# A change to a kernel

A Trainium2 kernel in Tile for eight cores. Each change is traced through the code before it is run; then its result is given, and at the end why.

## The inputs

From the reference program:

~~~python
D_MODEL = 1024
BATCH = 1
SEQ = 4096
DEPTH = 1
MIX_WIDTH = D_MODEL
GLA_HEADS = 4
GLA_WIDTH = MIX_WIDTH // 2
GLA_DV = GLA_WIDTH // GLA_HEADS
GLA_DK = GLA_DV // 2
GLA_QK = GLA_HEADS * GLA_DK
GLA_GATE_RANK = 16
GLA_GATE_NORM = 16.0
GDN_HEADS = 4
GDN_WIDTH = MIX_WIDTH - GLA_WIDTH
GDN_DK = GDN_WIDTH // GDN_HEADS
GDN_DV = GDN_DK
CONV_WIDTH = 4
CHUNK = 64
LN_EPS = 1e-5
RMS_EPS = 1e-6
ALPHA = (2.0 * DEPTH) ** 0.25
BETA_INIT = (8.0 * DEPTH) ** -0.25
IN_SIZES = (
    GLA_QK,
    GLA_QK,
    GLA_WIDTH,
    GLA_GATE_RANK,
    GLA_WIDTH,
    3 * GDN_WIDTH,
    GDN_HEADS,
    GDN_HEADS,
    GDN_WIDTH,
)
IN_COLS = sum(IN_SIZES)
kernel_name = 'hymba_gla_gdn_deepnorm_adaln'
_first_inputs = setup_float32
_narrow_inputs = setup_float32
~~~

The reference program's inputs, by name, type and shape, before any split over the cores:

~~~text
x: bfloat16 [1, 4096, 1024]
c: bfloat16 [1, 1024]
w_ada: bfloat16 [1, 1024, 3072]
b_ada: bfloat16 [1, 3072]
w_in: bfloat16 [1, 1024, 3608]
gla_w_gate_up: bfloat16 [1, 16, 256]
gla_b_gate: bfloat16 [1, 256]
gla_norm_w: bfloat16 [1, 128]
gdn_conv_w: bfloat16 [1, 4, 1536]
gdn_a_log: bfloat16 [1, 4]
gdn_dt_bias: bfloat16 [1, 4]
gdn_norm_w: bfloat16 [1, 128]
w_out: bfloat16 [1, 1024, 1024]
ln_w: bfloat16 [1, 1024]
ln_b: bfloat16 [1, 1024]
~~~

## The kernel

This version passes the check below. Parts that the changes do not touch are left out, as marked.

~~~python
import numpy as np
import ml_dtypes
from concourse import bass, mybir
from concourse.libnrt import PhysicalAddress, get_dma_mask_from_physical, logical_to_physical_core_id
from concourse.kernels.custom_comms.mesh import tile_mesh_allgather_device, tile_mesh_alltoall_device
BF = mybir.dt.bfloat16
F32 = mybir.dt.float32
AF = mybir.ActivationFunctionType
OP = mybir.AluOpType
GROUPS = [list(range(8))]
ALPHA = 2.0 ** 0.25
MESH = ("core_a", "core_b", "hbm")
LEVELS = (2, 4, 8, 16, 32, 64)
def input_shard_spec():
    return {"w_ada": (None, None, MESH), "b_ada": (None, MESH)}
def _const_table():
    r = np.arange(128)
    p, f = r[:, None], r[None, :]
    eye = (p == f).astype(np.float32)
    cols = [
        ("I", eye),
        ("TRI", (p <= f).astype(np.float32)),
# ... lines 23 to 41 left out
def kernel(tc, ins, outs):
# ... lines 43 to 53 left out
    with es:
        cpool = es.enter_context(tc.sbuf_pool(name="consts", bufs=1))
        wpool = es.enter_context(tc.sbuf_pool(name="weights", bufs=1))
        hp = es.enter_context(tc.sbuf_pool(name="half", bufs=1))
        dp = es.enter_context(tc.sbuf_pool(name="dbl", bufs=2))
        psA = es.enter_context(tc.psum_pool(name="psA", bufs=3))
        drp = es.enter_context(tc.tile_pool(name="drp", bufs=1, space=bass.MemoryType.DRAM))
# ... lines 61 to 63 left out
        def pa(shape=(128, 512), dt=F32):
            cnt[0] += 1
            return psA.tile(list(shape), dt, name=f"pa{cnt[0]}", tag="mm")
        def pb(shape=(128, 512), dt=F32):
            cnt[0] += 1
            return psB.tile(list(shape), dt, name=f"pb{cnt[0]}", tag="mx")
        def pc_(shape=(128, 512), dt=F32):
            cnt[0] += 1
            return psC.tile(list(shape), dt, name=f"pc{cnt[0]}", tag="mc")
        mm = nc.tensor.matmul
        act = nc.scalar.activation
        V = nc.vector
        G = nc.gpsimd
        I32 = mybir.dt.int32
        def bc(ap2, n):
            return ap2.unsqueeze(1).broadcast_to([128, n, ap2.shape[1]])
        def sb(x):
            return x.unsqueeze(2).broadcast_to([128, 4, 128])
        tiny = cpool.tile([128, 128], BF, name="tiny")
        V.memset(tiny[:], 0.0)
        ct = cpool.tile([128, table.shape[1]], BF, name="ct")
# ... lines 85 to 88 left out
        wada = hp.tile([128, 8, 384], BF, name="wada", tag="scr")
        nc.sync.dma_start(out=wada[:, 0:4], in_=ins["w_ada"][0, 0:512].rearrange("(k p) n -> p k n", p=128))
        nc.sync.dma_start(out=wada[:, 4:8], in_=ins["w_ada"][0, 512:1024].rearrange("(k p) n -> p k n", p=128))
        nw = cpool.tile([128, 2], BF, name="nw")
        def C(n):
            o, w = offs[n]
            return ct[:, o : o + w]
        I = C("I")
        halo = hp.tile([128, 1024], BF, name="halo", tag="attT0")
        G.memset(halo[:], 0.0)
        xs = []
        def load_x(h):
            xt = cpool.tile([128, 2, 1024], BF, name=f"xt{h}")
            xs.append(xt)
            base = pid_sp * 256 + h * 2048
            nc.sync.dma_start(
                out=xt[:], in_=ins["x"][0, bass.ds(base, 256), :].rearrange("(t p) n -> p t n", p=128)
            )
        flag = cpool.tile([128, 1], F32, name="flag")
# ... lines 108 to 113 left out
        def wload(name, a, n):
            t = wpool.tile([128, 8, n], BF, name=name, tag=name)
            nc.sync.dma_start(out=t[:], in_=win[:, :, a : a + n])
            return t
        w_k = wload("w_k", 2064, 512)
        nc.sync.dma_start(out=ct[:, 128:], in_=table_d[:, 128:])
        wsm = wpool.tile([128, 8, 128], BF, name="wsm")
# ... lines 121 to 123 left out
        gup = wpool.tile([128, 256], BF, name="gup")
# ... lines 125 to 127 left out
        hd = cpool.tile([128, 8], BF, name="hd")
# ... lines 129 to 131 left out
        w_vv = wload("w_vv", 2576, 512)
        w_qkv = [w_q, w_k, w_vv]
        w_gqk = wload("w_gqk", 0, 512)
# ... lines 135 to 138 left out
        w_og = wpool.tile([128, 2, 8, 512], BF, name="w_og", tag="w_og")
        nc.sync.dma_start(out=w_og[:, 0], in_=win[:, :, 1040:1552])
        nc.sync.dma_start(out=w_og[:, 1], in_=win[:, :, 3096:3608])
        wo = wpool.tile([128, 8, 1024], BF, name="wout")
# ... lines 143 to 145 left out
        tinyT = cpool.tile([128, 64], F32, name="tinyT")
        V.tensor_copy(out=tinyT[:], in_=ptn[:, 0:64])
        c_sb = cpool.tile([128, 8], BF, name="c_sb")
        V.tensor_copy(out=c_sb[:], in_=ptn[:, 0:8])
# ... lines 150 to 155 left out
        mod_m = cpool.tile([128, 3], F32, name="mod_m")
        V.tensor_tensor(out=mod_m[:], in0=pm[:, 0:3], in1=tinyT[:, 8:11], op=OP.add)
        mod = cpool.tile([128, 8, 3], F32, name="mod")
        tile_mesh_allgather_device(tc, mod[:], mod_m[:], "R p f -> S p R f", replica_groups=GROUPS)
        dg = wpool.tile([128, 12, 4, 128], BF, name="dg", tag="dg")
        def diag(cs):
            for c in cs:
                for j in range(4):
                    V.tensor_scalar(out=dg[:, c, j, :], in0=I, scalar1=convf[:, j, c : c + 1], scalar2=None, op0=OP.mult)
        nwh = cpool.tile([128, 2], F32, name="nwh")
        V.tensor_scalar(out=nwh[:], in0=nw[:], scalar1=0.5, scalar2=None, op0=OP.mult)
        n1 = {}
        for s in LEVELS[:-1]:
            n1[s] = wpool.tile([128, 8, 128], BF, name=f"n1_{s}")
            G.tensor_copy(out=n1[s][:], in_=bc(I, 8))
        n1[64] = wpool.tile([128, 8, 64], BF, name="n1_64")
        sbd = wpool.tile([128, 2, 2, 2, 128], BF, name="sbd")
        G.memset(sbd[:], 0.0)
        qbd = wpool.tile([128, 2, 2, 256], BF, name="qbd")
        G.memset(qbd[:], 0.0)
        nexpa = cpool.tile([128, 4], F32, name="nexpa")
        act(nexpa[:], hd[:, 0:4], AF.Exp)
        V.tensor_scalar(out=nexpa[:], in0=nexpa[:], scalar1=-1.0, scalar2=None, op0=OP.mult)
        modf = mod[:].rearrange("p r t -> p (r t)")
        sc1 = cpool.tile([128, 8], F32, name="sc1")
        V.tensor_scalar(out=sc1[:], in0=modf[:, 8:16], scalar1=1.0, scalar2=None, op0=OP.add)
        shf = modf[:, 0:8]
        def scale_wout():
            gcol = cpool.tile([128, 8], BF, name="gcol")
            V.tensor_scalar(out=gcol[:], in0=modf[:, 16:24], scalar1=1.0, scalar2=1.0 / ALPHA, op0=OP.add, op1=OP.mult)
            grep_ = hp.tile([128, 1024], BF, name="grep", tag="sil0")
# ... lines 187 to 196 left out
        mhalf = hp.tile([128, 1], F32, name="mhalf")
        G.memset(mhalf[:], -0.5)
        def rsqrt(dst, x, shape):
            G.tensor_tensor(out=dst, in0=x, in1=mhalf[:, 0:1].broadcast_to([128] + list(shape)) if len(shape) == 1 else mhalf[:, 0:1].unsqueeze(1).broadcast_to([128] + list(shape)), op=OP.pow)
        st = [dict(), dict()]
        hTs = [hp.tile([128, 8, 260], BF, name=f"hT{h}") for h in range(2)]
        qkvT = hp.tile([128, 12, 256], BF, name="qkvT")
        glaqk = hp.tile([128, 2, 2, 256], BF, name="glaqk")
        def h_transpose(h):
# ... lines 206 to 218 left out
            if h == 0:
# ... lines 220 to 222 left out
                hh = cpool.tile([128, 8, 8], F32, name="hh")
# ... lines 224 to 229 left out
        def qkv_part(h, order):
            hT = hTs[h]
            pend = []
            def conv(c, r0, r1):
# ... lines 234 to 238 left out
                th = dp.tile([128, 2, 256], BF, name=f"th{h}_{c}", tag="th")
# ... lines 240 to 242 left out
                if c < 8:
                    sq = hp.tile([128, 2, 256], BF, name=f"sq{h}_{c}", tag=f"sq{c}")
                    G.tensor_tensor(out=sq[:], in0=qkvT[:, c : c + 2, :], in1=qkvT[:, c : c + 2, :], op=OP.mult)
                    st[h][f"sq{c}"] = sq
            for c in order:
                raws = []
                for e in range(2):
# ... lines 250 to 254 left out
                    raw = dp.tile([128, 260], BF, name=f"raw{h}_{c + e}", tag=f"raw{e}")
# ... lines 256 to 264 left out
        def gqk(h):
            S, hT = st[h], hTs[h]
            for i, o in ((1, 256), (0, 0)):
                pt = pa((128, 2, 256))
                for g in range(2):
                    for k in range(8):
                        mm(pt[:, g, :], lhsT=w_gqk[:, k, o + g * 128 : o + (g + 1) * 128], rhs=hT[:, k, 4:260],
                           start=(k == 0), stop=(k == 7))
                    if g == 0:
                        yield
                act(glaqk[:, i], pt[:], AF.Copy)
                yield
        def vproj(h):
            S, hT = st[h], hTs[h]
            if h == 0:
                vt = hp.tile([128, 2, 512], BF, name="vt0")[:]
            else:
                dgl = wpool.tile([128, 12, 4, 128], BF, name="dgl", tag="dg")[:].rearrange("p a b c -> p (a b c)")
# ... lines 283 to 293 left out
        def ogproj(h):
            S, hT = st[h], hTs[h]
            if h == 0:
                sil = hp.tile([128, 2, 2, 512], BF, name="sil0", tag="sil0")[:]
            else:
                sil = late["ln"][:, 0:4, :].rearrange("p (a b) n -> p a b n", a=2)
            S["sil"] = sil
            for t in range(2):
                for e in range(2):
                    w = w_og[:, e]
                    po = pa()
                    for k in range(8):
                        mm(po[:], lhsT=hT[:, k, 4 + t * 128 : 4 + (t + 1) * 128], rhs=w[:, k, :], start=(k == 0), stop=(k == 7))
                        if k in (1, 3, 5):
                            yield
                    th = dp.tile([128, 512], BF, name=f"tg{h}_{e}_{t}", tag="th")
                    act(th[:], po[:], AF.Tanh, scale=0.5)
                    V.scalar_tensor_tensor(out=sil[:, t, e, :], in0=th[:], scalar=1.0, in1=po[:], op0=OP.add, op1=OP.mult)
                    yield
        def small_gates(h):
# ... lines 314 to 317 left out
            smT = hp.tile([128, 256], BF, name=f"smT{h}", tag="smT")
# ... lines 319 to 326 left out
            scr = hp.tile([128, 6160], BF, name=f"scr{h}", tag="scr")
            pos = [0]
            def carve(shape, dt):
                n = int(np.prod(shape)) * (2 if dt == F32 else 1)
                ap = scr[:, pos[0] : pos[0] + n]
                pos[0] += n
                assert pos[0] <= 6160
                if dt == F32:
                    ap = ap.bitcast(F32)
                if len(shape) > 1:
                    names = "abcd"[: len(shape)]
                    ap = ap.rearrange("p (" + " ".join(names) + ") -> p " + " ".join(names),
                                      **{k: v for k, v in zip(names, shape)})
                return ap
# ... lines 341 to 347 left out
            GT = carve([2, 4, 128], BF)
            S["GT"] = GT
            S["az"] = scr[:, 0:512].rearrange("p (a b c) -> p a b c", a=2, b=2)
            xa = dp.tile([128, 2, 4], F32, name=f"xa{h}", tag="xa")
            V.tensor_tensor(out=xa[:], in0=pab[:, :, 0:4], in1=bc(hd[:, 4:8], 2), op=OP.add)
            tb = dp.tile([128, 2, 4], F32, name=f"tb{h}", tag="tb")
# ... lines 354 to 359 left out
            sp = dp.tile([128, 8], F32, name=f"sp{h}", tag="sp")
            V.scalar_tensor_tensor(out=sp[:], in0=xa[:].rearrange("p t h -> p (t h)"), scalar=0.0, in1=az[:, 512:520],
                                   op0=OP.max, op1=OP.add)
            gb = dp.tile([128, 2, 4], BF, name=f"gb{h}", tag="gb")
            V.tensor_tensor(out=gb[:], in0=sp[:].rearrange("p (t h) -> p t h", t=2), in1=bc(nexpa[:], 2), op=OP.mult)
            gf = gb[:].rearrange("p t h -> p (t h)")
            gf32 = dp.tile([128, 8], F32, name=f"gf32{h}", tag="gf32")
# ... lines 367 to 369 left out
            be = dp.tile([128, 2, 4], F32, name=f"be{h}", tag="be")
# ... lines 371 to 382 left out
            ed = dp.tile([128, 3, 2, 4], F32, name=f"ed{h}", tag="ed")
# ... lines 384 to 386 left out
            for t in range(2):
# ... lines 388 to 391 left out
                L = hp.tile([128, 4, 128], BF, name=f"L{h}{t}", tag=f"L{t}")
# ... lines 393 to 395 left out
            for t in range(2):
# ... lines 397 to 399 left out
                LT = hp.tile([128, 4, 128], BF, name=f"LT{h}{t}", tag=f"LT{t}")
# ... lines 401 to 404 left out
                Et = hp.tile([128, 4, 128], BF, name=f"E{h}{t}", tag=f"E{t}")
# ... lines 406 to 412 left out
            def fl(t):
                return t.rearrange("p g t -> p (g t)")
# ... lines 415 to 418 left out
            dec = hp.tile([128, 2, 2], F32, name=f"dec{h}", tag=f"dec{h}")
# ... lines 420 to 422 left out
        def gla_local(h):
            S = st[h]
# ... lines 425 to 430 left out
            if h == 0:
                attT = hp.tile([128, 1024], BF, name="attT0", tag="attT0")[:].rearrange("p (a b c) -> p a b c", a=2, b=4)
                qb = hp.tile([128, 2, 256], BF, name="qb0")[:]
                upd = hp.tile([128, 2, 2, 128], BF, name="upd0")[:]
# ... lines 435 to 466 left out
            EX = hp.tile([128, 8, 228], BF, name=f"EX{h}", tag="EX")
            S["EX"] = EX
            dd = dp.tile([128, 2], F32, name=f"dd{h}", tag="dd")
# ... lines 470 to 479 left out
        GX = hp.tile([128, 2, 8, 128], BF, name="GX")
        Z = hp.tile([128, 8, 128], BF, name="Z")[:]
        mix0 = hp.tile([128, 8192], BF, name="mix0", tag="mix0")
        RHS = mix0[:, 0:2048].rearrange("p (a b c) -> p a b c", a=2, b=4)
        qE = hp.tile([128, 2, 4, 128], BF, name="qE")
        GA, X = GX[:, 0], GX[:, 1]
        def split(tl, s, par):
            return tl.rearrange("p q (b e s) -> p q b e s", e=2, s=s)[:, :, :, par, :]
        def slots(h):
            S = st[h]
            S["slot0"] = wpool.tile([128, 8, 512], BF, name="slot0", tag="w_q")[:].rearrange("p a b -> p (a b)")
            S["slot1"] = wpool.tile([128, 8, 512], BF, name="slot1", tag="w_k")[:].rearrange("p a b -> p (a b)")
        def gdn_local(h):
            S = st[h]
            ed, be = S["ed"], S["be"]
            if h == 0:
                KQ = mix0[:, 2048:4096].rearrange("p (a b c) -> p a b c", a=2, b=4)
                UW = mix0[:, 4096:6144].rearrange("p (a b c) -> p a b c", a=2, b=4)
                MTQ = mix0[:, 6144:8192].rearrange("p (a b c) -> p a b c", a=2, b=4)
            else:
                sl0, sl1 = S["slot0"], S["slot1"]
                KQ = sl0[:, 0:2048].rearrange("p (a b c) -> p a b c", a=2, b=4)
                UW = sl0[:, 2048:4096].rearrange("p (a b c) -> p a b c", a=2, b=4)
                MTQ = sl1[:, 0:2048].rearrange("p (a b c) -> p a b c", a=2, b=4)
            if h == 0:
                BM = hp.tile([128, 4, 256], BF, name="BM0")[:]
            else:
                BM = S["dgl"][:, 1024:2048].rearrange("p (a b) -> p a b", a=4)
            B0, M0 = BM[:, :, 0:128], BM[:, :, 128:256]
            MT, QpT = MTQ[:, :, :, 0:128], MTQ[:, :, :, 128:256]
            S["KQ"], S["UW"], S["MT"], S["QpT"], S["B0"] = KQ, UW, MT, QpT, B0
            pss = pb((128, 2, 8))
            for c in (4, 6):
                for e in range(2):
# ... lines 514 to 516 left out
            ssk = dp.tile([128, 2, 4], F32, name=f"ssk{h}", tag="ssk")
            V.tensor_scalar(out=ssk[:], in0=pss[:, :, 4:8], scalar1=4e-6, scalar2=None, op0=OP.add)
            rk2 = dp.tile([128, 2, 4], F32, name=f"rk2{h}", tag="rk2")
            V.reciprocal(out=rk2[:], in_=ssk[:])
            brk2 = dp.tile([128, 2, 4], F32, name=f"brk2{h}", tag="brk2")
            V.tensor_tensor(out=brk2[:], in0=be[:], in1=rk2[:], op=OP.mult)
            nb = dp.tile([128, 2, 4], F32, name=f"nb{h}", tag="nb")
            V.tensor_scalar(out=nb[:], in0=brk2[:], scalar1=-1.0, scalar2=None, op0=OP.mult)
            for t in range(2):
                ts = slice(t * 128, (t + 1) * 128)
                pA = pb((128, 4, 128))
                for hh in range(4):
                    mm(pA[:, hh, :], lhsT=qkvT[:, 4 + hh, ts], rhs=qkvT[:, 4 + hh, ts], start=True, stop=True)
                L = S["L"][t]
                for hh in range(4):
                    V.scalar_tensor_tensor(out=L[:, hh, :], in0=pA[:, hh, :], scalar=nb[:, t, hh : hh + 1], in1=L[:, hh, :],
                                           op0=OP.mult, op1=OP.mult)
                V.tensor_tensor(out=GA[:, 4 * t : 4 * t + 4, :], in0=L[:], in1=bc(I, 4), op=OP.add)
                G.tensor_tensor(out=X[:, 4 * t : 4 * t + 4, :], in0=GA[:, 4 * t : 4 * t + 4, :], in1=bc(C("X1M"), 4), op=OP.mult)
                yield
            c2 = dp.tile([128, 2, 4], F32, name=f"c2{h}", tag="c2")
            V.tensor_tensor(out=c2[:], in0=nb[:], in1=ed[:, 0], op=OP.mult)
            for p in range(8):
                G.tensor_scalar(out=S["L"][p // 4][:, p % 4, :], in0=I, scalar1=ed[:, 1, p // 4, p % 4 : p % 4 + 1],
                                scalar2=None, op0=OP.mult)
            for t in range(2):
                pz1 = pb((128, 4, 128), BF)
                for p in range(4):
                    nc.tensor.transpose(out=pz1[:, p, :], in_=GA[:, 4 * t + p, :], identity=I)
                V.tensor_tensor(out=Z[:, 4 * t : 4 * t + 4, :], in0=pz1[:], in1=bc(C("Z1M"), 4), op=OP.mult)
                yield
            def side():
                for t in range(2):
                    ts = slice(t * 128, (t + 1) * 128)
                    pk = pb((128, 4, 128), BF)
                    for c in range(4):
                        nc.tensor.transpose(out=pk[:, c, :], in_=qkvT[:, 4 + c, ts], identity=I)
                    V.tensor_tensor(out=RHS[:, t, :, 128:256], in0=pk[:], in1=sb(c2[:, t, :]), op=OP.mult)
                    for hh in range(4):
                        act(KQ[:, t, hh, 0:128], pk[:, hh, :], AF.Copy, scale=ed[:, 2, t, hh : hh + 1])
                    yield
                for t in range(2):
                    ts = slice(t * 128, (t + 1) * 128)
                    pQ = pb((128, 4, 128))
                    for hh in range(4):
                        mm(pQ[:, hh, :], lhsT=qkvT[:, 4 + hh, ts], rhs=qkvT[:, hh, ts], start=True, stop=True)
                    V.tensor_tensor(out=KQ[:, t, :, 128:256], in0=pQ[:], in1=S["LT"][t][:], op=OP.mult)
                    G.tensor_tensor(out=qE[:, t], in0=qkvT[:, 0:4, ts], in1=S["E"][t][:], op=OP.mult)
                    yield
                pss = pb((128, 2, 4))
                for c in (0, 2):
                    for e in range(2):
# ... lines 569 to 571 left out
                epsq = hp.tile([128, 2, 4], F32, name=f"epsq{h}")
                V.tensor_scalar(out=epsq[:], in0=pss[:], scalar1=4e-6, scalar2=1e-6 * 128, op0=OP.add, op1=OP.mult)
                S["epsq"] = epsq
                rk = dp.tile([128, 2, 4], F32, name=f"rk{h}", tag="rk")
                rsqrt(rk[:], ssk[:], (2, 4))
                c1 = dp.tile([128, 2, 4], F32, name=f"c1{h}", tag="c1")
                V.scalar_tensor_tensor(out=c1[:], in0=be[:], scalar=0.5, in1=rk[:], op0=OP.mult, op1=OP.mult)
                yield
                for t in range(2):
                    ts = slice(t * 128, (t + 1) * 128)
                    pv = pb((128, 4, 128), BF)
                    for c in range(4):
                        nc.tensor.transpose(out=pv[:, c, :], in_=qkvT[:, 8 + c, ts], identity=I)
                    V.tensor_tensor(out=RHS[:, t, :, 0:128], in0=pv[:], in1=sb(c1[:, t, :]), op=OP.mult)
                    yield
            sd = side()
            for s in LEVELS:
# ... lines 589 to 591 left out
                def odd(q0, q1):
                    return n1[s][:, q0:q1, :].unsqueeze(2) if last else split(n1[s][:], s, 1)[:, q0:q1]
                for t in range(2):
                    p1 = pb((128, 4, 64))
                    for p in range(4):
                        mm(p1[:, p, :], lhsT=GA[:, 4 * t + p, :], rhs=split(Z, s, 1)[:, 4 * t + p], start=True, stop=True)
                    V.tensor_tensor(out=odd(4 * t, 4 * t + 4), in0=p1[:].rearrange("p q (b s) -> p q b s", s=s), in1=lm, op=OP.mult)
                yield
                next(sd, None)
                for t in range(2):
                    p3 = pb((128, 4, 64))
                    for p in range(4):
                        q = 4 * t + p
                        mm(p3[:, p, :], lhsT=X[:, q, :], rhs=odd(q, q + 1)[:, 0], start=True, stop=True)
                    act(split(Z, s, 1)[:, 4 * t : 4 * t + 4], p3[:].rearrange("p q (b s) -> p q b s", s=s), AF.Copy)
                    if not last:
                        p2 = pb((128, 4, 64))
                        for p in range(4):
                            q = 4 * t + p
                            mm(p2[:, p, :], lhsT=n1[s][:, q, :], rhs=split(X, s, 0)[:, q], start=True, stop=True)
                        act(split(X, s, 0)[:, 4 * t : 4 * t + 4], p2[:].rearrange("p q (b s) -> p q b s", s=s), AF.Copy)
                yield
                next(sd, None)
            for _ in sd:
                pass
            for t in range(2):
                for q in range(2):
                    pu = pb((128, 2, 256))
                    for e in range(2):
                        hh = 2 * q + e
                        mm(pu[:, e, :], lhsT=Z[:, 4 * t + hh, :], rhs=RHS[:, t, hh, :], start=True, stop=True)
                    act(UW[:, t, 2 * q : 2 * q + 2, :], pu[:], AF.Copy)
                yield
            def evac(q, o, i):
                if q == 0:
                    act(o, i, AF.Copy)
                else:
                    V.tensor_copy(out=o, in_=i)
            for q in range(2):
                pbm = pb((128, 2, 256))
                for e in range(2):
                    hh = 2 * q + e
                    mm(pbm[:, e, :], lhsT=KQ[:, 0, hh, 0:128], rhs=UW[:, 0, hh, :], start=True, stop=False)
                    mm(pbm[:, e, 128:256], lhsT=I, rhs=S["L"][0][:, hh, :], start=False, stop=True)
                evac(q, BM[:, 2 * q : 2 * q + 2, :], pbm[:])
            yield
            for t in (1, 0):
                for q in range(2):
                    pmq = pb((128, 2, 256))
                    for e in range(2):
                        hh = 2 * q + e
                        mm(pmq[:, e, :], lhsT=UW[:, t, hh, 128:256], rhs=KQ[:, t, hh, :], start=True, stop=False)
                        mm(pmq[:, e, 0:128], lhsT=I, rhs=S["L"][t][:, hh, :], start=False, stop=False)
                        mm(pmq[:, e, 128:256], lhsT=I, rhs=qE[:, t, hh, :], start=False, stop=True)
                    evac(q, MTQ[:, t, 2 * q : 2 * q + 2, :], pmq[:])
                yield
            EX = S["EX"]
            for q in range(2):
                pc = pb((128, 2, 256))
                for e in range(2):
                    hh = 2 * q + e
                    mm(pc[:, e, 0:128], lhsT=MT[:, 1, hh, :], rhs=B0[:, hh, :], start=True, stop=False)
                    mm(pc[:, e, 0:128], lhsT=KQ[:, 1, hh, 0:128], rhs=UW[:, 1, hh, 0:128], start=False, stop=True)
                    mm(pc[:, e, 128:256], lhsT=M0[:, hh, :], rhs=MT[:, 1, hh, :], start=True, stop=True)
                ex = EX[:, 4 * q : 4 * q + 4, :].rearrange("p (e j) f -> p e j f", e=2)
                for e in range(2):
                    act(ex[:, e, :, 0:128], bc(pc[:, e, 128:256], 2), AF.Copy)
                V.tensor_copy(out=ex[:, :, :, 128:192], in_=pc[:, :, 0:128].rearrange("p e (j c) -> p e j c", j=2))
            yield
        def exchange(h):
            S = st[h]
            EV = hp.tile([128, 8, 228], BF, name=f"EV{h}", tag="EV")
            S["EV"] = EV
            tile_mesh_alltoall_device(tc, EV[:], S["EX"][:], "R p S f -> S p R f", replica_groups=GROUPS)
        ST = [hp.tile([128, 9, 96], BF, name=f"ST{h}") for h in range(2)]
        V.memset(ST[0][:, 0, :], 0.0)
        def chain(h):
            S = st[h]
            EV, T = S["EV"], ST[h]
            if h == 1:
                V.tensor_copy(out=T[:, 0, :], in_=ST[0][:, 8, :])
            dcol = hp.tile([128, 8], F32, name=f"dc{h}", tag="dcol")
            V.tensor_copy(out=dcol[:], in_=EV[:, :, 224])
            for c in range(8):
                if c == 7:
                    back(h)
                    if h == 1:
                        break
                pS = pb((128, 64))
                mm(pS[:], lhsT=EV[:, c, 0:128], rhs=T[:, c, 0:64], start=True, stop=True)
                V.tensor_tensor(out=T[:, c + 1, 0:64], in0=pS[:], in1=EV[:, c, 128:192], op=OP.add)
                V.scalar_tensor_tensor(out=T[:, c + 1, 64:96], in0=T[:, c, 64:96], scalar=dcol[:, c : c + 1],
                                       in1=EV[:, c, 192:224], op0=OP.mult, op1=OP.add)
                yield
        def back(h):
            S = st[h]
            BK = hp.tile([128, 8, 96], BF, name=f"BK{h}", tag="BK")
            S["BK"] = BK
            tile_mesh_alltoall_device(tc, BK[:], ST[h][:, 0:8, :], "R p S f -> S p R f", replica_groups=GROUPS)
        def states(h):
            S = st[h]
            BK = S["BK"]
            S["S0"] = [BK[:, 2 * hh : 2 * hh + 2, 0:64] for hh in range(4)]
            S1 = hp.tile([128, 2, 256], BF, name=f"S1{h}", tag="sq4")[:].rearrange("p a b -> p (a b)").rearrange("p (a b) -> p a b", a=4)
            S["S1"] = [S1[:, hh, :] for hh in range(4)]
            p1 = pb((128, 4, 128))
            for hh in range(4):
                mm(p1[:, hh, :], lhsT=S["MT"][:, 0, hh, :], rhs=S["S0"][hh], start=True, stop=True)
            V.tensor_tensor(out=S1, in0=p1[:], in1=S["B0"], op=OP.add)
            for g2 in range(2):
                sl = slice(64 * g2, 64 * g2 + 64)
                bk = BK[sl, :, 64:96].rearrange("p (g i) f -> p g i f", g=2)
                act(sbd[sl, 0, :, g2, :].rearrange("p g (i f) -> p g i f", i=4), bk, AF.Copy)
                for g in range(2):
                    V.scalar_tensor_tensor(out=sbd[sl, 1, g, g2, :].rearrange("p (i f) -> p i f", i=4), in0=bk[:, g],
                                           scalar=S["dec"][sl, 0, g : g + 1],
                                           in1=S["upd"][sl, 0, g, :].rearrange("p (i f) -> p i f", i=4),
                                           op0=OP.mult, op1=OP.add)
        def outputs(h, lead):
            S = st[h]
            states(h)
            yield
            if h == 1:
                oscs = [st[1]["dgl"][:, 2048:6144],
                        wpool.tile([128, 8, 512], BF, name="osc11", tag="w_vv")[:].rearrange("p a b -> p (a b)")]
            else:
                oscs = [wpool.tile([128, 8, 512], BF, name=f"osc{h}{t}", tag=("w_vv", "w_gqk")[t])[:].rearrange("p a b -> p (a b)")
                        for t in range(2)]
            def tile(t):
                osc = oscs[t]
                px, py_, pz_ = ((pc_, pa, pa), (pb, pb, pc_), (pb, pb, pa), (pc_, pb, pc_))[2 * h + t]
                pd = px((128, 4, 128))
                for hh in range(4):
                    mm(pd[:, hh, :], lhsT=S["KQ"][:, t, hh, 128:256], rhs=S["UW"][:, t, hh, 0:128], start=True, stop=False)
                    mm(pd[:, hh, :], lhsT=S["QpT"][:, t, hh, :], rhs=S[f"S{t}"][hh], start=False, stop=True)
                ss = dp.tile([128, 8], F32, name=f"ss{h}{t}", tag="ss")
                junk = dp.tile([128, 128], BF, name=f"jk{h}{t}", tag="junk")
                for hh in range(4):
                    act(junk[:], pd[:, hh, :], AF.Square, accum_out=ss[:, 4 + hh : 5 + hh])
                yield
                pg = px((128, 4, 128))
                for g in range(2):
                    mm(pg[:, 2 * g : 2 * g + 2, :], lhsT=S["qb"][:, g, t * 128 : (t + 1) * 128], rhs=sbd[:, t, g, :, :],
                       start=True, stop=False)
                    for e in range(2):
                        hh = 2 * g + e
                        mm(pg[:, hh, :], lhsT=S["attT"][:, t, hh, :], rhs=S["vt"][:, t, hh * 128 : (hh + 1) * 128],
                           start=False, stop=(e == 1))
                for hh in range(4):
                    act(junk[:], pg[:, hh, :], AF.Square, accum_out=ss[:, hh : hh + 1])
                yield
                rs = dp.tile([128, 8], F32, name=f"rs{h}{t}", tag="rs")
                V.scalar_tensor_tensor(out=rs[:, 4:8], in0=ss[:, 4:8], scalar=2.0 / 256, in1=S["epsq"][:, t, :],
                                       op0=OP.mult, op1=OP.add)
                V.tensor_scalar(out=rs[:, 0:4], in0=ss[:, 0:4], scalar1=2.0 / 256, scalar2=64e-6, op0=OP.mult, op1=OP.add)
                rsqrt(rs[:], rs[:], (8,))
                yield
                y = osc[:, 0:1024].rearrange("p (a b) -> p a b", a=8)
                for i in range(8):
                    src = pg if i < 4 else pd
                    V.scalar_tensor_tensor(out=y[:, i, :], in0=src[:, i % 4, :], scalar=rs[:, i : i + 1],
                                           in1=S["sil"][:, t, i // 4, (i % 4) * 128 : (i % 4 + 1) * 128],
                                           op0=OP.mult, op1=OP.mult)
                yield
                yield
                py = py_((128, 8, 128), BF)
                for i in range(8):
                    nc.tensor.transpose(out=py[:, i, :], in_=y[:, i, :], identity=I)
                yT = osc[:, 1024:2048].rearrange("p (a b) -> p a b", a=8)
                for i in range(2):
                    act(yT[:, 4 * i : 4 * i + 4, :], py[:, 4 * i : 4 * i + 4, :], AF.Copy, scale=nwh[:, i : i + 1])
                yield
                yield
                st6 = dp.tile([128, 2, 6], F32, name=f"st6{h}{t}", tag="st6")
                pzs = []
                for n in range(2):
                    pz = pz_()
                    pzs.append(pz)
                    mm(pz[:], lhsT=I, rhs=xs[h][:, t, n * 512 : (n + 1) * 512], start=True, stop=False)
                    for k in range(8):
                        mm(pz[:], lhsT=yT[:, k, :], rhs=wo[:, k, n * 512 : (n + 1) * 512], start=False, stop=(k == 7))
                        if k % 2 == 1 and k < 7:
                            yield
                    V.bn_stats(out=st6[:, n, :], in_=pz[:])
                    yield
                mv = dp.tile([128, 2], F32, name=f"mv{h}{t}", tag="mv")
                V.bn_aggr(out=mv[:], in_=st6[:].rearrange("p a b -> p (a b)"))
                rstd = dp.tile([128, 1], F32, name=f"rstd{h}{t}", tag="rstd")
                V.tensor_scalar(out=mv[:, 1:2], in0=mv[:, 1:2], scalar1=1e-5 / (ALPHA * ALPHA), scalar2=None,
                                op0=OP.add)
                rsqrt(rstd[:], mv[:, 1:2], (1,))
                nmu = dp.tile([128, 1], F32, name=f"nmu{h}{t}", tag="nmu")
                V.scalar_tensor_tensor(out=nmu[:], in0=mv[:, 0:1], scalar=-1.0, in1=rstd[:], op0=OP.mult, op1=OP.mult)
                zn = osc[:, 2048:3072]
                ob = osc[:, 3072:4096]
                act(zn[:, 0:512], pzs[0][:], AF.Identity, bias=nmu[:], scale=rstd[:])
                if h == 1:
                    V.tensor_scalar(out=zn[:, 512:1024], in0=pzs[1][:], scalar1=rstd[:], scalar2=nmu[:], op0=OP.mult, op1=OP.add)
                else:
                    act(zn[:, 512:1024], pzs[1][:], AF.Identity, bias=nmu[:], scale=rstd[:])
                V.tensor_tensor(out=ob, in0=zn, in1=late["w"], op=OP.mult)
                V.tensor_tensor(out=ob, in0=ob, in1=late["b"], op=OP.add)
                send_out(h, t, ob)
                yield
            g0, g1 = tile(0), tile(1)
            for i in range(lead):
                next(g0)
                yield
            live = [g1, g0]
            while live:
                for g in list(live):
                    if next(g, "end") == "end":
                        live.remove(g)
                    else:
                        yield
        POOL, SP = mybir.EngineType.Pool, mybir.EngineType.SP
        def send_out(h, t, ob):
            rows = out[0, h * 2048 : (h + 1) * 2048, :].rearrange("(s t p) n -> t s p n", s=8, t=2, p=128)[t]
            if h == 0:
                recv = drp.tile([8, 128, 1024], BF, name=f"evo{h}{t}")
                slot = lambda r: recv[r]
            else:
                if t == 0:
                    recv = wpool.tile([128, 8192], BF, name="recv0", tag="w_og")
                else:
                    recv = hp.tile([128, 8192], BF, name="recv1", tag="mix0")
                slot = lambda r: recv[:, r * 1024 : (r + 1) * 1024]
            with tc.collective(replica_groups=GROUPS, shared_outs=[recv[:]], sems=2, stream=f"out{h}{t}") as cc:
                for arm in tc.SwitchCoreId([POOL, SP], n=128):
                    rank = arm.logical % 8
                    phys = [logical_to_physical_core_id(arm.logical - rank + r) for r in range(8)]
                    if rank == 0:
                        nc.sync.dma_start(out=rows[0], in_=ob)
                        cc.wait_entry_barrier(synchronizes=[recv[:]])
                        for sem, lo, hi in ((cc.sems[0], 1, 4), (cc.sems[1], 4, 8)):
                            inc = sum(bin(get_dma_mask_from_physical(phys[r], phys[0])).count("1") for r in range(lo, hi))
                            part = recv[lo:hi] if h == 0 else recv[:, lo * 1024 : hi * 1024]
                            cc.wait_inc(sem, inc, acquire=[part])
                            if h == 0:
                                for r in range(lo, hi):
                                    nc.sync.dma_start(out=rows[r], in_=slot(r))
                            else:
                                nc.sync.dma_start(out=rows[lo:hi].rearrange("s p n -> p s n"),
                                                  in_=part.rearrange("p (s n) -> p s n", s=hi - lo))
                    else:
                        pa_ = PhysicalAddress.from_phys(phys[0])
                        cc.remote_dma(slot(rank), ob, remote_sem=cc.sems[0 if rank < 4 else 1], pid=pa_.pnc, routing_id=pa_.rid,
                                      dma_engine_mask=get_dma_mask_from_physical(phys[rank], phys[0]))
        late = {}
        def late_loads():
            tl = wpool.tile([128, 8, 512], BF, name="late", tag="w_v")
            late["ln"] = tl
            late["w"] = tl[:, 4:6, :].rearrange("p a b -> p (a b)")
            late["b"] = tl[:, 6:8, :].rearrange("p a b -> p (a b)")
            nc.sync.dma_start(out=late["w"], in_=ins["ln_w"][0, :].partition_broadcast(128))
            nc.sync.dma_start(out=late["b"], in_=ins["ln_b"][0, :].partition_broadcast(128))
            yield
        def run(level, gen):
            with tc.high_priority(offset=tc.cur_priority - level * 4000):
                for _ in gen:
                    pass
        def chainit(*gens):
            for g in gens:
                yield from g
        def alternate(*gens):
            live = list(gens)
            while live:
                for g in list(live):
                    if next(g, "end") == "end":
                        live.remove(g)
                    else:
                        yield
        def once(fn, *args):
            fn(*args)
            yield
# ... lines 867 to 870 left out
        run(2, qkv_part(0, (4, 6)))
        with tc.issue_after(st[0]["h_last"].ins):
            run(3, once(diag, (0, 1, 2, 3)))
            run(4, once(diag, (8, 9, 10, 11)))
# ... lines 875 to 883 left out
        run(7, qkv_part(1, (0, 2)))
        run(3, chain(0))
        run(7, gqk(1))
        run(7, qkv_part(1, (8, 10)))
# ... lines 888 to 893 left out
        og0, og1, o0 = ogproj(0), ogproj(1), outputs(0, 4)
        def pull(gen, n):
            for _ in range(n):
                if next(gen, "end") == "end":
                    break
        with tc.manual_schedule(engines={mybir.EngineType.PE}):
            pull(og0, 4)
            for _ in chain(1):
                pull(og0, 1)
            pull(og0, 99)
            pull(o0, 5)
            for i, _ in enumerate(o0):
                if i % 3 == 0 and i < 24:
                    pull(og1, 1)
            for _ in outputs(1, 4):
                pull(og1, 1)
~~~

## The check

Each version is built for the chip and then run in the instruction-level simulator with its race detector on. The run must end, and the outputs must be finite and agree with the reference within bounds. A version can fail by a data race, a semaphore race, a deadlock, NaN or inf, wrong values, a read of memory that it has not written, or a refusal by the build. The simulator fills memory that was never written with NaN and refuses most reads of bytes that still belong to an earlier tile. Tile gives a tile its slot at its first write; tiles of one tag take their slots in the order in which the code first writes them, while other ready work may be reordered; a deadlock over slots is found when the kernel is built.

## Change 1, to the kernel above

~~~diff
--- before.py
+++ after.py
@@ -652,7 +652,7 @@
                     hh = 2 * q + e
                     mm(pc[:, e, 0:128], lhsT=MT[:, 1, hh, :], rhs=B0[:, hh, :], start=True, stop=False)
                     mm(pc[:, e, 0:128], lhsT=KQ[:, 1, hh, 0:128], rhs=UW[:, 1, hh, 0:128], start=False, stop=True)
-                    mm(pc[:, e, 128:256], lhsT=M0[:, hh, :], rhs=MT[:, 1, hh, :], start=True, stop=True)
+                    S["g_last"] = mm(pc[:, e, 128:256], lhsT=M0[:, hh, :], rhs=MT[:, 1, hh, :], start=True, stop=True)
                 ex = EX[:, 4 * q : 4 * q + 4, :].rearrange("p (e j) f -> p e j f", e=2)
                 for e in range(2):
                     act(ex[:, e, :, 0:128], bc(pc[:, e, 128:256], 2), AF.Copy)
@@ -707,103 +707,85 @@
                                            scalar=S["dec"][sl, 0, g : g + 1],
                                            in1=S["upd"][sl, 0, g, :].rearrange("p (i f) -> p i f", i=4),
                                            op0=OP.mult, op1=OP.add)
-        def outputs(h, lead):
+        def osc_tile(h, t):
+            if (h, t) == (1, 0):
+                return st[1]["dgl"][:, 2048:6144]
+            tag = "w_gqk" if (h, t) == (0, 1) else "w_vv"
+            return wpool.tile([128, 8, 512], BF, name=f"osc{h}{t}", tag=tag)[:].rearrange("p a b -> p (a b)")
+        def out_tile(h, t):
             S = st[h]
-            states(h)
-            yield
-            if h == 1:
-                oscs = [st[1]["dgl"][:, 2048:6144],
-                        wpool.tile([128, 8, 512], BF, name="osc11", tag="w_vv")[:].rearrange("p a b -> p (a b)")]
+            osc = osc_tile(h, t)
+            px, py_, pz_ = ((pc_, pb, pa), (pb, pb, pa), (pc_, pb, pc_), (pb, pb, pa))[2 * h + t]
+            ss = dp.tile([128, 8], F32, name=f"ss{h}{t}", tag="ss")
+            rs = dp.tile([128, 8], F32, name=f"rs{h}{t}", tag="rs")
+            junk = dp.tile([128, 128], BF, name=f"jk{h}{t}", tag="junk")
+            y = osc[:, 0:1024].rearrange("p (a b) -> p a b", a=8)
+            pd = px((128, 4, 128))
+            for hh in range(4):
+                mm(pd[:, hh, :], lhsT=S["KQ"][:, t, hh, 128:256], rhs=S["UW"][:, t, hh, 0:128], start=True, stop=False)
+                mm(pd[:, hh, :], lhsT=S["QpT"][:, t, hh, :], rhs=S[f"S{t}"][hh], start=False, stop=True)
+            pg = px((128, 4, 128))
+            for g in range(2):
+                mm(pg[:, 2 * g : 2 * g + 2, :], lhsT=S["qb"][:, g, t * 128 : (t + 1) * 128], rhs=sbd[:, t, g, :, :],
+                   start=True, stop=False)
+                for e in range(2):
+                    hh = 2 * g + e
+                    mm(pg[:, hh, :], lhsT=S["attT"][:, t, hh, :], rhs=S["vt"][:, t, hh * 128 : (hh + 1) * 128],
+                       start=False, stop=(e == 1))
+            for src, o in ((pd, 4), (pg, 0)):
+                for hh in range(4):
+                    act(junk[:], src[:, hh, :], AF.Square, accum_out=ss[:, o + hh : o + hh + 1])
+                r4 = rs[:, o : o + 4]
+                if o:
+                    V.scalar_tensor_tensor(out=r4, in0=ss[:, 4:8], scalar=2.0 / 256, in1=S["epsq"][:, t, :],
+                                           op0=OP.mult, op1=OP.add)
+                else:
+                    V.tensor_scalar(out=r4, in0=ss[:, 0:4], scalar1=2.0 / 256, scalar2=64e-6, op0=OP.mult, op1=OP.add)
+                rsqrt(r4, r4, (4,))
+            for src, o in ((pd, 4), (pg, 0)):
+                for hh in range(4):
+                    V.scalar_tensor_tensor(out=y[:, o + hh, :], in0=src[:, hh, :], scalar=rs[:, o + hh : o + hh + 1],
+                                           in1=S["sil"][:, t, o // 4, hh * 128 : (hh + 1) * 128],
+                                           op0=OP.mult, op1=OP.mult)
+            yield
+            py = py_((128, 8, 128), BF)
+            for i in (4, 5, 6, 7, 0, 1, 2, 3):
+                nc.tensor.transpose(out=py[:, i, :], in_=y[:, i, :], identity=I)
+            yT = osc[:, 1024:2048].rearrange("p (a b) -> p a b", a=8)
+            for i in (1, 0):
+                act(yT[:, 4 * i : 4 * i + 4, :], py[:, 4 * i : 4 * i + 4, :], AF.Copy, scale=nwh[:, i : i + 1])
+            yield
+            st6 = dp.tile([128, 2, 6], F32, name=f"st6{h}{t}", tag="st6")
+            pzs = []
+            for n in range(2):
+                pz = pz_()
+                pzs.append(pz)
+                mm(pz[:], lhsT=I, rhs=xs[h][:, t, n * 512 : (n + 1) * 512], start=True, stop=False)
+                for i, k in enumerate((4, 5, 6, 7, 0, 1, 2, 3)):
+                    mm(pz[:], lhsT=yT[:, k, :], rhs=wo[:, k, n * 512 : (n + 1) * 512], start=False, stop=(i == 7))
+                    if i % 2 == 1 and i < 7:
+                        yield
+                V.bn_stats(out=st6[:, n, :], in_=pz[:])
+                if n == 0:
+                    yield
+            mv = dp.tile([128, 2], F32, name=f"mv{h}{t}", tag="mv")
+            V.bn_aggr(out=mv[:], in_=st6[:].rearrange("p a b -> p (a b)"))
+            rstd = dp.tile([128, 1], F32, name=f"rstd{h}{t}", tag="rstd")
+            V.tensor_scalar(out=mv[:, 1:2], in0=mv[:, 1:2], scalar1=1e-5 / (ALPHA * ALPHA), scalar2=None, op0=OP.add)
+            rsqrt(rstd[:], mv[:, 1:2], (1,))
+            nmu = dp.tile([128, 1], F32, name=f"nmu{h}{t}", tag="nmu")
+            V.scalar_tensor_tensor(out=nmu[:], in0=mv[:, 0:1], scalar=-1.0, in1=rstd[:], op0=OP.mult, op1=OP.mult)
+            zn = osc[:, 2048:3072]
+            ob = osc[:, 3072:4096]
+            act(zn[:, 0:512], pzs[0][:], AF.Identity, bias=nmu[:], scale=rstd[:])
+            if (h, t) == (1, 1):
+                V.tensor_scalar(out=zn[:, 512:1024], in0=pzs[1][:], scalar1=rstd[:], scalar2=nmu[:], op0=OP.mult, op1=OP.add)
             else:
-                oscs = [wpool.tile([128, 8, 512], BF, name=f"osc{h}{t}", tag=("w_vv", "w_gqk")[t])[:].rearrange("p a b -> p (a b)")
-                        for t in range(2)]
-            def tile(t):
-                osc = oscs[t]
-                px, py_, pz_ = ((pc_, pa, pa), (pb, pb, pc_), (pb, pb, pa), (pc_, pb, pc_))[2 * h + t]
-                pd = px((128, 4, 128))
-                for hh in range(4):
-                    mm(pd[:, hh, :], lhsT=S["KQ"][:, t, hh, 128:256], rhs=S["UW"][:, t, hh, 0:128], start=True, stop=False)
-                    mm(pd[:, hh, :], lhsT=S["QpT"][:, t, hh, :], rhs=S[f"S{t}"][hh], start=False, stop=True)
-                ss = dp.tile([128, 8], F32, name=f"ss{h}{t}", tag="ss")
-                junk = dp.tile([128, 128], BF, name=f"jk{h}{t}", tag="junk")
-                for hh in range(4):
-                    act(junk[:], pd[:, hh, :], AF.Square, accum_out=ss[:, 4 + hh : 5 + hh])
-                yield
-                pg = px((128, 4, 128))
-                for g in range(2):
-                    mm(pg[:, 2 * g : 2 * g + 2, :], lhsT=S["qb"][:, g, t * 128 : (t + 1) * 128], rhs=sbd[:, t, g, :, :],
-                       start=True, stop=False)
-                    for e in range(2):
-                        hh = 2 * g + e
-                        mm(pg[:, hh, :], lhsT=S["attT"][:, t, hh, :], rhs=S["vt"][:, t, hh * 128 : (hh + 1) * 128],
-                           start=False, stop=(e == 1))
-                for hh in range(4):
-                    act(junk[:], pg[:, hh, :], AF.Square, accum_out=ss[:, hh : hh + 1])
-                yield
-                rs = dp.tile([128, 8], F32, name=f"rs{h}{t}", tag="rs")
-                V.scalar_tensor_tensor(out=rs[:, 4:8], in0=ss[:, 4:8], scalar=2.0 / 256, in1=S["epsq"][:, t, :],
-                                       op0=OP.mult, op1=OP.add)
-                V.tensor_scalar(out=rs[:, 0:4], in0=ss[:, 0:4], scalar1=2.0 / 256, scalar2=64e-6, op0=OP.mult, op1=OP.add)
-                rsqrt(rs[:], rs[:], (8,))
-                yield
-                y = osc[:, 0:1024].rearrange("p (a b) -> p a b", a=8)
-                for i in range(8):
-                    src = pg if i < 4 else pd
-                    V.scalar_tensor_tensor(out=y[:, i, :], in0=src[:, i % 4, :], scalar=rs[:, i : i + 1],
-                                           in1=S["sil"][:, t, i // 4, (i % 4) * 128 : (i % 4 + 1) * 128],
-                                           op0=OP.mult, op1=OP.mult)
-                yield
-                yield
-                py = py_((128, 8, 128), BF)
-                for i in range(8):
-                    nc.tensor.transpose(out=py[:, i, :], in_=y[:, i, :], identity=I)
-                yT = osc[:, 1024:2048].rearrange("p (a b) -> p a b", a=8)
-                for i in range(2):
-                    act(yT[:, 4 * i : 4 * i + 4, :], py[:, 4 * i : 4 * i + 4, :], AF.Copy, scale=nwh[:, i : i + 1])
-                yield
-                yield
-                st6 = dp.tile([128, 2, 6], F32, name=f"st6{h}{t}", tag="st6")
-                pzs = []
-                for n in range(2):
-                    pz = pz_()
-                    pzs.append(pz)
-                    mm(pz[:], lhsT=I, rhs=xs[h][:, t, n * 512 : (n + 1) * 512], start=True, stop=False)
-                    for k in range(8):
-                        mm(pz[:], lhsT=yT[:, k, :], rhs=wo[:, k, n * 512 : (n + 1) * 512], start=False, stop=(k == 7))
-                        if k % 2 == 1 and k < 7:
-                            yield
-                    V.bn_stats(out=st6[:, n, :], in_=pz[:])
-                    yield
-                mv = dp.tile([128, 2], F32, name=f"mv{h}{t}", tag="mv")
-                V.bn_aggr(out=mv[:], in_=st6[:].rearrange("p a b -> p (a b)"))
-                rstd = dp.tile([128, 1], F32, name=f"rstd{h}{t}", tag="rstd")
-                V.tensor_scalar(out=mv[:, 1:2], in0=mv[:, 1:2], scalar1=1e-5 / (ALPHA * ALPHA), scalar2=None,
-                                op0=OP.add)
-                rsqrt(rstd[:], mv[:, 1:2], (1,))
-                nmu = dp.tile([128, 1], F32, name=f"nmu{h}{t}", tag="nmu")
-                V.scalar_tensor_tensor(out=nmu[:], in0=mv[:, 0:1], scalar=-1.0, in1=rstd[:], op0=OP.mult, op1=OP.mult)
-                zn = osc[:, 2048:3072]
-                ob = osc[:, 3072:4096]
-                act(zn[:, 0:512], pzs[0][:], AF.Identity, bias=nmu[:], scale=rstd[:])
-                if h == 1:
-                    V.tensor_scalar(out=zn[:, 512:1024], in0=pzs[1][:], scalar1=rstd[:], scalar2=nmu[:], op0=OP.mult, op1=OP.add)
-                else:
-                    act(zn[:, 512:1024], pzs[1][:], AF.Identity, bias=nmu[:], scale=rstd[:])
-                V.tensor_tensor(out=ob, in0=zn, in1=late["w"], op=OP.mult)
-                V.tensor_tensor(out=ob, in0=ob, in1=late["b"], op=OP.add)
-                send_out(h, t, ob)
-                yield
-            g0, g1 = tile(0), tile(1)
-            for i in range(lead):
-                next(g0)
-                yield
-            live = [g1, g0]
-            while live:
-                for g in list(live):
-                    if next(g, "end") == "end":
-                        live.remove(g)
-                    else:
-                        yield
+                act(zn[:, 512:1024], pzs[1][:], AF.Identity, bias=nmu[:], scale=rstd[:])
+            V.tensor_tensor(out=ob, in0=zn, in1=late["w"], op=OP.mult)
+            V.tensor_tensor(out=ob, in0=ob, in1=late["b"], op=OP.add)
+            send_out(h, t, ob)
+            yield
         POOL, SP = mybir.EngineType.Pool, mybir.EngineType.SP
         def send_out(h, t, ob):
             rows = out[0, h * 2048 : (h + 1) * 2048, :].rearrange("(s t p) n -> t s p n", s=8, t=2, p=128)[t]
@@ -891,19 +873,41 @@
         run(3, gdn_local(1))
         run(3, once(exchange, 1))
         run(10, late_loads())
-        og0, og1, o0 = ogproj(0), ogproj(1), outputs(0, 4)
+        og0, og1 = ogproj(0), ogproj(1)
+        tl = [out_tile(h, t) for h in range(2) for t in range(2)]
         def pull(gen, n):
             for _ in range(n):
                 if next(gen, "end") == "end":
                     break
         with tc.manual_schedule(engines={mybir.EngineType.PE}):
             pull(og0, 4)
-            for _ in chain(1):
+            with tc.issue_after(st[1]["g_last"].ins):
+                pull(og0, 6)
+            for i, _ in enumerate(chain(1)):
                 pull(og0, 1)
-            pull(og0, 99)
-            pull(o0, 5)
-            for i, _ in enumerate(o0):
-                if i % 3 == 0 and i < 24:
-                    pull(og1, 1)
-            for _ in outputs(1, 4):
-                pull(og1, 1)
+                if i == 2:
+                    states(0)
+            pull(tl[0], 1)
+            pull(og1, 4)
+            pull(tl[1], 1)
+            pull(og1, 5)
+            pull(tl[0], 1)
+            pull(og1, 2)
+            pull(tl[0], 4)
+            states(1)
+            pull(tl[0], 2)
+            pull(tl[2], 1)
+            pull(tl[0], 1)
+            pull(tl[1], 1)
+            pull(tl[0], 1)
+            pull(og1, 3)
+            pull(tl[1], 4)
+            pull(tl[3], 1)
+            pull(tl[1], 2)
+            pull(tl[2], 1)
+            pull(tl[1], 2)
+            pull(og1, 9)
+            pull(tl[2], 6)
+            pull(tl[3], 1)
+            pull(tl[2], 9)
+            pull(tl[3], 9)
~~~

### Trace

1. Hunks in order.
 - `gdn_local`: `S["g_last"] = mm(pc[:, e, 128:256], ...)` keeps the instruction handle; no buffer changes.
 - `outputs(h, lead)` with its inner `tile(t)` and 2-tile alternation becomes `osc_tile(h, t)` and the generator `out_tile(h, t)`. It touches PSUM tags `mm`, `mx`, `mc`; wpool tags `w_vv`, `w_gqk`; the `dgl` view; dp tags `ss`, `rs`, `junk`, `st6`, `mv`, `rstd`, `nmu`. `states(h)` is no longer called inside it. The yields are fewer: `pd`, `pg`, squares, `rs` and `y` all fall before the first one.
 - Tail: `o0` and `outputs(1, 4)` give way to an explicit list of `pull` calls on `og0`, `og1` and `tl[0..3]`, with `states(0)` inside the `chain(1)` loop and `states(1)` between pulls. Six pulls of `og0` stand under `tc.issue_after(st[1]["g_last"].ins)`.

2. Yields of each generator.
 - `ogproj`: per (t, e), three at `if k in (1, 3, 5)` and one after `V.scalar_tensor_tensor(out=sil[:, t, e, :], ...)`. That is 4 per block and 16 in all. The sil writes fall in pull 4 (t0,e0), pull 8 (t0,e1), pull 12 (t1,e0) and pull 16 (t1,e1).
 - `out_tile`: 1 after `y`, 2 after `yT`, 3 to 5 inside n=0, 6 after its `bn_stats`, 7 to 9 inside n=1, 10 after `send_out`.
 - `chain(1)`: c = 0..6 yield, then at c = 7 `back(h)` and `break`; 7 yields.

3. `og0`: 4 + 6 = 10 pulls, then 7 more in the chain loop. The 16th falls at i = 5, so all four blocks of `sil0` are traced before `pull(tl[0], 1)`. Does `tl[0]` or `tl[1]` read sil0 too early? No; all its writes precede.

4. `states(0)` at i = 2 of chain(1). It reads `BK0`, `MT`, `B0`, `upd0` and writes `S1` (tag `sq4`) and `sbd`. `BK1` has tag `BK` in `hp` with one slot, and `back(1)` is traced after i = 6, while `tl[0]` still reads `S["S0"]`, which are views of `BK0`. Can PE wait in a circle? BK1's first write waits for the release of BK0, whose last reader is the `pd` matmul in `tl[0]` pull 1. The first PE instructions needing BK1 come from `states(1)`, placed after `pull(tl[0], 4)`. PE thus reaches the reader of BK0 first; no circle here.

5. `sbd` and `S1` are overwritten by `states(1)`. The readers for h = 0 are in pull 1 of `tl[0]` (`sbd[:, 0]`) and pull 1 of `tl[1]` (`sbd[:, 1]`, `S["S1"]`). Both come before `states(1)`, so the overwrites wait on traced reads and the old values are used.

6. `osc` slots. `osc00` and `osc11` share `w_vv`. `osc11`'s first write is `y` in `tl[3]` pull 1. `tl[0]` has by then 1+1+4+2+1+1 = 10 pulls, with `send_out(0, 0)` traced, so the earlier occupant's last access precedes. `osc01` takes `w_gqk`, whose reader `gqk(1)` ran earlier. `osc10` is the `dgl` view at 2048:6144, the same range as in the old code; other users of `dgl` lie partly in lines left out (vproj).

7. PSUM tag `mm`, 3 slots. Holders: block (t1,e0) of og1 is open from pull 9 to pull 12 while `tl[0]` opens `pz0` and `pz1`; that makes 3. After og1's pull 12 and `tl[0]`'s end these are free. Block (t1,e1) opens in pull 13, then `tl[1]` opens two more; again 3, and `tl[1]` finishes with no further `mm` tile. No fourth is needed before a release. The bufs of `psB` and `psC` are in lines left out, so their totals cannot be formed.

8. Reads of `sil` for h = 1. `sil` is `late["ln"][:, 0:4, :]` seen as (a=2, b=2), so `sil[:, t, e]` is row 2t+e of the `late` tile. The running count of `og1`: `pull(og1, 4)` = 4, `pull(og1, 5)` = 9, `pull(og1, 2)` = 11. Then `pull(tl[2], 1)` reads `S["sil"][:, 0, o // 4, ...]`, rows 0 and 1, written in pulls 4 and 8. That read is served.

9. Is `tl[3]` served likewise? Before it stands `pull(og1, 3)`, giving 14, then `pull(tl[1], 4)` and `pull(tl[3], 1)`. `tl[3]` pull 1 runs up to the first yield, which stands after the `y` loop, so it executes `in1=S["sil"][:, t, o // 4, hh * 128 : (hh + 1) * 128]` with t = 1. For `(pd, 4)`, o // 4 = 1: row 3 of `late`. For `(pg, 0)`: row 2, written in pull 12.

10. Row 3 is written by the fourth block's `V.scalar_tensor_tensor(out=sil[:, 1, 1, :], ...)`, which belongs to pull 16. At 14 pulls that block has traced only k = 0..3 of its matmuls: pull 13 stops at k = 1, pull 14 at k = 3. The remaining pulls come with `pull(og1, 9)`, after `pull(tl[3], 1)`, `pull(tl[1], 2)`, `pull(tl[2], 1)` and `pull(tl[1], 2)`. So the read precedes the write in code.

11. Does anything else write row 3 under the name `late`? `late_loads` fills rows 4:6 (`ln_w`) and 6:8 (`ln_b`) only. The tile has tag `w_v`, so the bytes of row 3 are those left by whatever held that slot before. Dependencies come from accesses already traced; the later write can only be held behind this read, never the read behind it. Reordering by priority cannot mend that. In the old code `y` of h = 1's t = 1 came only after the lines `if i % 3 == 0 and i < 24: pull(og1, 1)` and `for _ in outputs(1, 4): pull(og1, 1)` had pulled step by step, a different interleaving.

12. Remaining places. `tl[2]` has 1+1+6+9 pulls, enough for 10, and `tl[3]` has 1+1+9, also enough. `recv0` in tag `w_og` is first written in `tl[2]`'s tenth pull, after `og1` has ended at 23 ≥ 16 pulls. The matmul order k = 4..7, 0..3 uses `stop=(i == 7)` on the last one issued and `start=True` on the x matmul; the sum is unchanged. `rsqrt(r4, r4, (4,))` runs on SBUF in gpsimd, which is legal there; per the Trainium skill's PSUM page gpsimd may not touch PSUM, and `rs` is not in it.

13. Weighing. The premature read of row 3 of `late` is fixed by the trace order and occurs on every schedule: four Vector instructions (hh = 0..3) of `tl[3]` take `in1` from 512 columns that the tile has not written and that still hold the earlier `w_v` occupant's bytes. No slot cycle was found in the printed lines to stop the build sooner. The forecast is a refused read of unwritten or foreign bytes in the simulator, with NaN or wrong values only as its consequence.

Verdict before the run: it reads memory that it has not written, or goes out of bounds (chance of passing: 4 in 100).

### Result

The version read memory that it had not written, or went out of bounds.

~~~text
concourse.bass_interp.WorkerFailure: Worker process crashed during simulation: 1 (exit code 1), 2 (exit code 1), 3 (exit code 1), 4 (exit code 1), 5 (exit code 1), 6 (exit code 1), 7 (exit code 1), 8 (exit code 1)
Worker 1 raised RuntimeError: Attempt to read data for sbuf tensor late_2076 (id: 162) accessed memory that's potentially conflicting with
- w_v_160 (line 115, id: 20)
(The other workers' errors are in this exception's `raised`, and on stderr.)
~~~

## Trying a fix

Steps 9 to 11 found it: the message's late_2076 is the tile behind `sil` of h = 1, and w_v_160, allocated at line 115, is the tag's earlier occupant. `pull(og1, 3)` ends at 14 pulls; `pull(tl[3], 1)` needs 16. Rows 0 to 2 are served.

~~~diff
--- before.py
+++ after.py
@@ -901,5 +901,5 @@
             pull(tl[1], 1)
             pull(tl[0], 1)
-            pull(og1, 3)
+            pull(og1, 5)
             pull(tl[1], 4)
             pull(tl[3], 1)
~~~

The count becomes 4 + 5 + 2 + 5 = 16, so all four `sil` blocks are traced before `tl[3]` reads rows 2 and 3. `pull(og1, 9)` then merely ends the generator. The last block frees its `mm` slot before `tl[1]` opens two, so pressure on that tag falls. A fault hidden so far could lie in the slots of `mx` and `mc`, whose numbers are not printed, or in the reordered `BK` exchange; no circle shows in the printed order. Chance of passing: 85 in 100.

The patched version passed the check.

The run confirms that 16 pulls of `og1` before `pull(tl[3], 1)` put the write of row 3 first; the patched version was not run on a chip. The patch cures the fault. It gives up the last two `og1` pulls as filler after `pull(tl[1], 2)`, where `pull(og1, 9)` now issues nothing. Another place to mend is a `pull(og1, 2)` directly before `pull(tl[3], 1)`, which no run tested.

## Why change 1 failed

Tile orders a read only after writes that are already traced, so a generator that fills a buffer must be pulled past the write before another generator's code reads it.

Before the change, `og1` got 8 pulls from the `o0` loop. Its 16th came in the `outputs(1, 4)` loop, ahead of the second tile's `y`.

On a chip (not run) the code makes the same early read: old `w_v` weights would multiply the last GDN outputs and give wrong values, so this is no checker-only objection.

The trace in hindsight. The forecast was right, by the real cause. Steps 9 and 10 decided it, and both hold. Step 11 left open who owned the bytes; the message settles that. Step 6 left `vproj` open and step 7 the bufs of `psB` and `psC`. The patched version's simulator pass shows that neither stopped it there; a chip was not run.

To carry over. When a generator schedule is rewritten as fixed pull counts, count each producer's pulls up to the one that writes each buffer row, and check that it precedes the pull whose code reads that row, especially when the row lies in a reused slot.
